# A change to a kernel

A Trainium2 kernel in raw Bass. Each change is traced through the code before it is run; then its result is given, and at the end why.

## The inputs

From the reference program:

~~~python
D_MODEL = 1024
BATCH = 1
SEQ = 1024
DEPTH = 2
DEC_BATCH = 8
DEC_SEQ = 4
PAST_LEN = 4096
PAGE_SIZE = 128
N_HEADS = 8
HEAD_DIM = 64
N_KV_HEADS = 2
GROUP = N_HEADS // N_KV_HEADS
ATTN_W = N_HEADS * HEAD_DIM
KV_W = N_KV_HEADS * HEAD_DIM
CONV_W = D_MODEL - ATTN_W
CONV_K = 3
WINDOW = 128
BLOCK = 128
W_BUF = min(WINDOW, PAST_LEN)
ROPE_THETA = 10000.0
PLE_DIM = 256
EPS = 1e-6
SCALE = HEAD_DIM ** -0.5
NEG = -1e30
IN_W = 2 * ATTN_W + 2 * KV_W + 4 * CONV_W
SPLITS = (ATTN_W, ATTN_W + KV_W, ATTN_W + 2 * KV_W, 2 * ATTN_W + 2 * KV_W,
          2 * ATTN_W + 2 * KV_W + CONV_W, 2 * ATTN_W + 2 * KV_W + 2 * CONV_W,
          2 * ATTN_W + 2 * KV_W + 3 * CONV_W)
kernel_name = "hymba_swa_sink_shortconv_ple_step"
_drawn_inputs = setup_inputs
def setup_inputs(seed: int = 0) -> dict:
    key = jax.random.key(seed)
    ks = jax.random.split(key, 18)
    f32 = jnp.float32
    n = lambda k, s, sc: jax.random.normal(k, s, f32) * sc
    return {
        "x_prompt": n(ks[0], (BATCH, SEQ, D_MODEL), 1.0),
        "x_sample": n(ks[1], (DEC_BATCH, DEC_SEQ, D_MODEL), 1.0),
        "cache_k": n(ks[2], (DEPTH, DEC_BATCH, W_BUF, N_KV_HEADS, HEAD_DIM), 1.0),
        "cache_v": n(ks[3], (DEPTH, DEC_BATCH, W_BUF, N_KV_HEADS, HEAD_DIM), 1.0),
        "state_conv": n(ks[4], (DEPTH, DEC_BATCH, CONV_K - 1, CONV_W), 1.0),
        "p_prompt": n(ks[5], (DEPTH, BATCH, SEQ, PLE_DIM), 1.0),
        "p_sample": n(ks[6], (DEPTH, DEC_BATCH, DEC_SEQ, PLE_DIM), 1.0),
        "g_norm": 1.0 + n(ks[7], (DEPTH, D_MODEL), 0.05),
        "w_in": n(ks[8], (DEPTH, D_MODEL, IN_W), D_MODEL ** -0.5),
        "sinks": n(ks[9], (DEPTH, N_HEADS), 0.5),
        "conv_w": n(ks[10], (DEPTH, CONV_K, CONV_W), CONV_K ** -0.5),
        "w_out": n(ks[11], (DEPTH, D_MODEL, D_MODEL), D_MODEL ** -0.5),
        "w_pg": n(ks[12], (DEPTH, D_MODEL, D_MODEL), D_MODEL ** -0.5),
        "w_pp": n(ks[13], (DEPTH, PLE_DIM, D_MODEL), PLE_DIM ** -0.5),
        "g_final": 1.0 + n(ks[14], (D_MODEL,), 0.05),
    }
def setup_inputs(seed=0):
    import zlib
    import numpy as np
    out = dict(_drawn_inputs(seed))
    spreads = {}
    factors = {'sinks': 8.0}
    for name, (base, spread) in spreads.items():
        noise = np.random.default_rng([zlib.crc32(name.encode()), seed]).standard_normal(out[name].shape)
        drawn = base * np.exp(spread * noise) if base else spread * noise
        out[name] = __import__('jax').numpy.asarray(drawn.astype(out[name].dtype))
    for name, factor in factors.items():
        out[name] = (out[name] * factor).astype(out[name].dtype)
    return out
~~~

## The kernel

This version passes the check below. Parts that the changes do not touch are left out, as marked.

~~~python
from contextlib import ExitStack
import concourse.bass as bass
from concourse import mybir
F32 = mybir.dt.float32
F32R = mybir.dt.float32r
U32 = mybir.dt.uint32
ALU = mybir.AluOpType
ACT = mybir.ActivationFunctionType
AX = mybir.AxisListType
P = 128
NEG = -1e30
EPS = 1e-6
def hybrid_trunk(nc, x_prompt, x_sample, cache_k, cache_v, state_conv, p_prompt, p_sample, g_norm, w_in,
# ... lines 14 to 16 left out
    DEPTH, D = g_norm.shape
    SEQ = x_prompt.shape[1]
    DB, DS, _ = x_sample.shape
    NS = DB * DS
    T = SEQ + NS
    KT = D // P
    NCH = 3
    CH = T // NCH
    NB = SEQ // P
    PLE = p_prompt.shape[3]
    KP = PLE // P
    HD = cache_k.shape[4]
    H = sinks.shape[1]
    G = H // 2
# ... lines 31 to 34 left out
    LASTB = T - P
    assert T == NCH * CH and CH <= 512 and KT == 8 and HD == 64 and WB == P and G == 4 and CW == 4 * P
# ... lines 37 to 39 left out
    A_TILES = [("k", 0, C_K)] + [("q", t, C_Q) for t in range(4)] + [("v", 0, C_V)]
    for j in range(4):
        A_TILES += [("cg", j, C_CG), ("hc", j, C_HC), ("gc", j, C_GC), ("bg", j, C_BG)]
    A_TILES += [("ga", t, C_GA) for t in range(4)]
    NA = len(A_TILES)
# ... lines 45 to 51 stand in the diff
    P_LOADS, P_TURNS = (1, 4, 6), (2, 4, 6)
    def start_of(u):
        return AT0 + 12 * u // 5
    def at_slot(slot, **after):
        return [u for u in range(2 * NB) for d in after.values() if start_of(u) + d == slot]
# ... lines 57 to 62 left out
    def loads_of(w):
# ... lines 64 to 66 left out
        return 3 if f < NA + KT else 2
    def loaded_count(w):
        return 16 * sum(loads_of(i) for i in range(w % 2, w + 1, 2))
    def last_group(w):
        l, f = divmod(w, FT)
        if f < NA + KT:
            return l * GROUPS + NCH * f + NCH - 1
        return l * GROUPS + A_SLOTS + B_SLOTS + 2 * (NCH * (f - NA - KT) + NCH) - 1
    def uses(bank, g):
        return (g + 3 - bank) // 4
    def gates(l, kind, j, c):
        return l * B_SLOTS + (0 if kind == "gc" else 4 * NCH) + NCH * j + c + 1
# ... lines 79 to 83 left out
    with ExitStack() as ctx:
        at = [nc.sbuf_base + (-nc.sbuf_base) % 32]
        def place(name, shape, dtype, offset=None):
            n = 4
            for s in shape[1:]:
                n *= s
            if offset is None:
                offset = at[0]
# ... lines 92 to 103 stand in the diff
            vc.append(place(f"vc{i}", [P, DB, P], F32, lo + 4 * T + 8192)[0])
            pw.append(place(f"pw{i}", [P, 2, 8, P], F32R, lo + 4 * T + 4096)[0])
            if i == 0:
                xfin, _ = place("xfin", [P, KT, T], F32, off)
                ynat, _ = place("ynat", [P, 2, D], F32, lo)
            else:
                xnat, _ = place("xnat", [P, NB + 1, D], F32, off)
        stage, _ = place("stage", [P, 2, KT + KP, P], F32)
        ws, _ = place("ws", [P, 2, 2, KT + KP, P], F32R)
        kT, off = place("kT", [P, T], F32)
        vsb, _ = place("vsb", [P, NB // 2, 2, 2, HD], F32R)
        vsmp, _ = place("vsmp", [P, P], F32)
        cosT, cos_at = place("cosT", [P, T], F32)
        sinT, _ = place("sinT", [P, T], F32)
        qst, _ = place("qst", [P, 2, G, P], F32R, cos_at)
        kst, _ = place("kst", [P, 2, 2, 2 * P], F32R, cos_at + 2 * G * P * 4)
        pT, _ = place("pT", [P, 2, KP, T], F32R, off)
        rb, _ = place("rb", [P, T], F32)
        up, off = place("up", [P, 2 + SEQ], F32)
        vraw, _ = place("vraw", [P, T], F32, off)
        us, _ = place("us", [P, DB, 2 + DS], F32)
        acc, _ = place("acc", [P, T], F32, off)
# ... lines 126 to 132 left out
        vlast, _ = place("vlast", [P, P], F32)
        ident, _ = place("ident", [P, P], F32)
        ones, _ = place("ones", [P, P], F32)
# ... lines 136 to 138 left out
        gT, _ = place("gT", [P, DEPTH + 1, KT], F32)
# ... lines 140 to 144 left out
        nr, _ = place("nr", [P, 7, NB + 1], F32)
# ... lines 146 to 153 left out
        ytmp = yc[:, 0:T].rearrange("p (c n) -> p c n", c=NCH)
# ... lines 155 to 157 left out
        ring = psum("ring", [P, 4, 512])
# ... lines 159 to 162 left out
        x_turns = [aux[:, 0:2, :], aux[:, 2:4, :], ring[:, 2:4, :]]
        y_turns = [pS] + [ring[:, i:i + 2, :].rearrange("p a n -> p (a n)") for i in (0, 2)]
        y_turns.append(aux[:, 2:4, :].rearrange("p a n -> p (a n)"))
# ... lines 166 to 168 left out
        Y_AT = (0, 3, 0, 1, 2, 0, 1, 2, 0)
        def y_part(b):
            return [p for p, (a, z) in enumerate(PARTS) if a <= b < z][0]
        def y_of(b):
            return ynat[:, b, :] if b < 2 else xnat[:, b, :]
        def y_stored(b):
# ... lines 175 to 184 stand in the diff
            tail_ready tail_turned tail_taken tail_out p_in p_turned2 p_hi p_lo pad_ready
            gf_in y_scaled y_turned y_ready0 y_ready1 y_out cache_out dve_step pool_step""".split()
        S = {n: ctx.enter_context(nc.semaphore(n)) for n in names}
        const_made, consts_in = S["const_made"], S["consts_in"]
# ... lines 189 to 194 stand in the diff
            return slice(c * CH, (c + 1) * CH)
        def xblock(b):
            return (b * P, P) if b < NB else (SEQ, NS)
        block = ctx.enter_context(nc.Block())
        @block.sync
        def _(sp):
            for l in range(DEPTH):
                for f in range(FT):
# ... lines 203 to 209 stand in the diff
                        sp.wait_ge(w_lo, w - 1)
                        sp.wait_ge(w_hi, w - 1)
                    if f < NA:
                        kind, j, c0 = A_TILES[f]
                        src = w_in[l].rearrange("(k p) n -> p k n", p=P)
                        if kind in ("q", "ga"):
                            for i in range(2):
                                c = c0 + (j + 4 * i) * HD
                                sp.dma_start(stage[:, s, 0:KT, i * HD:(i + 1) * HD],
                                             src[:, :, c:c + HD]).then_inc(loaded[s], 16)
                        else:
                            c = c0 + j * P
                            sp.dma_start(stage[:, s, 0:KT, :], src[:, :, c:c + P]).then_inc(loaded[s], 16)
                    elif f < NA + KT:
# ... lines 224 to 230 left out
                    else:
                        c = (f - NA - KT) * P
                        sp.dma_start(stage[:, s, 0:KT, :], w_pg[l, :, c:c + P]
                                     .rearrange("(t p) n -> p t n", p=P)).then_inc(loaded[s], 16)
                        sp.dma_start(stage[:, s, KT:KT + KP, :], w_pp[l, :, c:c + P]
                                     .rearrange("(t p) n -> p t n", p=P)).then_inc(loaded[s], 16)
                    if w == 2:
                        with nc.allow_non_contiguous_dma("a few small vectors, one value to a partition"):
                            for i in range(DEPTH):
                                for r in range(3):
                                    sp.dma_start(cwT[:, i, r, :], conv_w[i, r].rearrange("(k p) -> p k", p=P))\
                                      .then_inc(consts_in, 16)
                                sp.dma_start(sink[:, i, :], sinks[i:i + 1, :].to_broadcast([P, H])).then_inc(consts_in, 16)
                            sp.dma_start(dmask[:], decode_mask).then_inc(consts_in, 16)
                            sp.dma_start(gT[:, DEPTH, :], g_final.rearrange("(k p) -> p k", p=P)).then_inc(S["gf_in"], 16)
                    if f == (1 if l else 2):
                        if l == 0:
                            sp.wait_ge(S["x_turned"], NB + 1)
# ... lines 249 to 252 left out
                        sp.dma_start(cosT[:], rope_cos).then_inc(S["tables_in"], 16)
                        sp.dma_start(sinT[:], rope_sin).then_inc(S["tables_in"], 16)
                        sp.dma_start(comb[0:2 * DB, :, :].rearrange("p a n -> p (a n)"),
                                     state_conv[l].rearrange("b r n -> (b r) n")).then_inc(S["sc_in"], 16)
                        sp.dma_start(kside, cache_k[l].rearrange("b k g d -> k b (g d)")).then_inc(S["kc_in"], 16)
# ... lines 258 to 275 left out
            for b in range(NB + 1):
# ... lines 277 to 279 left out
                else:
                    sp.dma_start(y_sample.rearrange("b s d -> (b s) d"), xnat[P - NS:P, b, :]).then_inc(S["y_out"], 16)
# ... lines 282 to 285 left out
        def _(pool):
            pool.memset(ident[:], 0.0).then_inc(S["pool_step"], 1)
            pool.memset(prev_mask[:], 1.0).then_inc(S["pool_step"], 1)
            pool.wait_ge(S["pool_step"], 2)
            pool.affine_select(out=ident[:], in_=ident[:], compare_op=ALU.not_equal, fill=1.0, base=0,
                               pattern=[[-1, P]], channel_multiplier=1).then_inc(const_made, 1)
            pool.affine_select(out=prev_mask[:], in_=prev_mask[:], compare_op=ALU.is_gt, fill=0.0, base=0,
                               pattern=[[1, P]], channel_multiplier=-1).then_inc(const_made, 1)
# ... lines 294 to 300 stand in the diff
                cur, prev = dict(compare_op=ALU.is_ge, channel_multiplier=-1), dict(compare_op=ALU.is_gt, channel_multiplier=1)
                for part, ready in enumerate((S["ph_done"], S["pl_done"])):
                    own = slice(4 * part, 4 * part + 4)
                    pool.wait_ge(ready, l * 2 * NB + u + 1)
                    pool.affine_select(out=halves[:, 0, own], in_=halves[:, 1, own], fill=0.0, base=0,
# ... lines 306 to 314 left out
            for l in range(DEPTH):
                for f in range(FT):
                    w = l * FT + f
                    s, n = w % 2, KT if f < NA + KT else KT + KP
                    pool.wait_ge(loaded[s], loaded_count(w))
                    if f < NA:
                        for k in range(0, n, 2):
                            part = stage[:, s, k:k + 2, :]
                            scaled = nc.gpsimd.tensor_tensor(part, part, gT[:, l, k:k + 2].rearrange("p (k a) -> p k a", a=1)
                                                             .to_broadcast([P, 2, P]), ALU.mult)
                        scaled.then_inc(w_scaled, 1)
                    masks(l, f, (1, 2, 3))
                    pool.wait_ge(w_hi, w + 1)
                    for k in range(0, n, 2):
                        rest = nc.gpsimd.tensor_tensor(ws[:, s, 1, k:k + 2, :], stage[:, s, k:k + 2, :],
                                                       ws[:, s, 0, k:k + 2, :].bitcast(F32), ALU.subtract)
# ... lines 331 to 342 stand in the diff
                        mm = nc.tensor.matmul(out, ws[:, w % 2, wp, kw, :], x[:, xp, kx, cs],
                                              start=(i == 0 and wp == 0 and xp == 0), stop=(i == n - 1 and wp == 1))
                mm.then_inc(group_done, 1)
            def scores(l, u):
# ... lines 347 to 357 left out
            def turn(l, u):
                pe.wait_ge(S["probs_ready"], count(l, u) + 1)
                pe.wait_ge(S["pl_done"], l * 2 * NB + u)
                for t in range(4):
                    mm = nc.tensor.transpose(pT1[:, t * P:(t + 1) * P], combs[u % 2][:, t, :], ident[:])
# ... lines 363 to 378 left out
            def decode_cache(l):
                mx = 1 - l % 2
                pe.wait_ge(S["q_packed"], l + 1)
                pe.wait_ge(S["kc_taken"], l + 1)
                pe.wait_ge(S["v_taken"], 2 * (l + 1))
                pe.wait_ge(S["v_lo"], 2 * (l + 1))
# ... lines 385 to 389 left out
            def decode_scores(l, g):
                rows = slice(g * HD, (g + 1) * HD)
# ... lines 392 to 405 left out
            def decode_pv(l, g):
                rows = slice(g * HD, (g + 1) * HD)
                pe.wait_ge(S["pt_taken"], 4 * l + 2 * (g + 1))
                pe.wait_ge(S["o_taken"], l * (2 * NB + 1))
                pe.wait_ge(S["sc_taken"], l + 1)
# ... lines 411 to 433 left out
            def turn_y(b):
                t0 = b * P if b < NB else LASTB
                pe.wait_ge(S["y_scaled"], B_SLOTS - 2 + y_part(b))
                last = [i for i in range(b) if Y_AT[i] == Y_AT[b]]
                if last:
                    pe.wait_ge(*y_stored(last[-1]))
                elif Y_AT[b] in (1, 2):
                    for i in (2 * Y_AT[b] - 2, 2 * Y_AT[b] - 1):
                        pe.wait_ge(free[i], uses(i, DEPTH * GROUPS))
                for k in range(KT):
                    mm = nc.tensor.transpose(y_turns[Y_AT[b]][:, k * P:(k + 1) * P], xfin[:, k, t0:t0 + P], ident[:])
                mm.then_inc(S["y_turned"], 1)
            def broadcast(l):
                pe.wait_ge(S["diag_done"], l + 1)
                for b in range(NB):
                    mm = nc.tensor.matmul(pS[:, b * P:(b + 1) * P], ones[:], diag[:, b, :], start=True, stop=True)
                    if b == 3:
                        mm.then_inc(S["bcast_done"], 1)
                mm = nc.tensor.matmul(pO[:, 0:P], ones[:], diag[:, NB, :], start=True, stop=True)
                mm.then_inc(S["bcast_done"], 1)
            def turn_x(b):
                n = xblock(b)[1]
                pe.wait_ge(x_in[b], 16)
                if b >= 3:
                    pe.wait_ge(S["x_lo"], b - 2)
                for k in range(KT):
                    mm = nc.tensor.transpose(x_turns[b % 3][:, k // 4, (k % 4) * P:(k % 4) * P + n],
# ... lines 461 to 466 stand in the diff
                g0 = l * GROUPS
                for f in range(NA):
# ... lines 469 to 483 stand in the diff
                            broadcast(l)
                        if s == KC_TURN:
                            pe.wait_ge(S["kc_in"], 16 * (l + 1))
                            pe.wait_ge(S["rb_done"], 3 * (l + 1))
                            for b in range(DB):
                                mm = nc.tensor.transpose(pS[:, b * P:(b + 1) * P], kside[:, b, :], ident[:])
                            mm.then_inc(S["kc_turned"], 1)
                        if s == SC_TURN:
                            pe.wait_ge(S["sc_in"], 16 * (l + 1))
                            for j in range(4):
                                mm = nc.tensor.transpose(pO[:, j * 2 * DB:(j + 1) * 2 * DB], comb[0:2 * DB, j, :],
                                                         ident[0:2 * DB, 0:2 * DB])
                            mm.then_inc(S["sc_turned"], 1)
                        if s == V_TURN:
                            for g in range(g0 + 15, g0 + 18):
                                pe.wait_ge(free[g % 4], uses(g % 4, g + 1))
                            pe.wait_ge(S["kc_taken"], l + 1)
                            pe.wait_ge(S["sc_taken"], l + 1)
                            for b in range(NB):
                                nc.tensor.transpose(pS[:, b * P:(b + 1) * P], vraw[:, b * P:(b + 1) * P], ident[:])
                            mm = nc.tensor.transpose(pO[0:NS, 0:P], vraw[:, SEQ:T], ident[:])
                            mm.then_inc(S["v_turned"], 1)
# ... lines 506 to 528 left out
                for f in range(KT):
                    w = l * FT + NA + f
                    pe.wait_ge(w_lo, w + 1)
                    for c in range(NCH):
                        waits = None
                        if f == 0:
                            waits = lambda i, c=c: (S["mix_split"], l * B_SLOTS + NCH * i + c + 1)
                        group(g0 + NCH * f + c, w, mx, [(k, k) for k in (4, 5, 6, 7, 0, 1, 2, 3)], cols(c), waits)
# ... lines 537 to 551 left out
                for f in range(KT):
                    w = l * FT + NA + KT + f
                    pe.wait_ge(w_lo, w + 1)
                    for c in range(NCH):
# ... lines 556 to 560 left out
                        waits = None
                        if f == 0:
                            waits = lambda i, c=c: (S["mid_split"], l * B_SLOTS + NCH * i + c + 1)
                        group(g0 + 2 * s + 1, w, xa, [(k, k) for k in range(KT)], cols(c), waits)
# ... lines 565 to 579 left out
        def _(sc):
            def split_weights(w):
                f = w % FT
                n = KT if f < NA + KT else KT + KP
                if f < NA:
                    sc.wait_ge(w_scaled, (w // FT) * NA + f + 1)
                else:
                    sc.wait_ge(loaded[w % 2], loaded_count(w))
                if w >= 2:
                    sc.wait_ge(group_done, last_group(w - 2) + 1)
                    sc.wait_ge(w_lo, w - 1)
                nc.scalar.activation(ws[:, w % 2, 0, 0:n, :], stage[:, w % 2, 0:n, :], ACT.Copy).then_inc(w_hi, 1)
            def bank(g):
                sc.wait_ge(group_done, g + 1)
                return ring[:, g % 4, 0:CH]
# ... lines 595 to 610 stand in the diff
                t0, n = xblock(b)
                sc.wait_ge(S["x_turned"], b + 1)
                src = x_turns[b % 3].rearrange("p a (k n) -> p (a k) n", n=P)[:, :, 0:n]
# ... lines 614 to 623 stand in the diff
                nc.scalar.activation(nr[:, 1, bs], nr[:, 0, bs], ACT.Sqrt).then_inc(S["root_done"], 1)
            def y_evict(b):
                sc.wait_ge(S["y_turned"], b + 1)
                sc.wait_ge(S["r_done"], 1 + y_part(b))
                nc.scalar.activation(y_of(b), y_turns[Y_AT[b]], ACT.Copy, scale=nr[:, 5, b:b + 1])\
                  .then_inc(y_ready[1], 1)
            sums = 0
            for l in range(DEPTH):
                xa, mx = act[l % 2], act[1 - l % 2]
                m = 1 - l % 2
                g0 = l * GROUPS
                for s in range(A_SLOTS):
                    f, c = s // NCH, s % NCH
                    w = l * FT + f
                    kind, j, _ = A_TILES[f]
                    g = g0 + s
                    freed = (free[g % 4], uses(g % 4, g + 1))
                    if c == 0 and w >= 1:
                        split_weights(w + 1)
# ... lines 643 to 649 left out
                    for u in at_slot(s, split=-3):
                        b, gg = u // 2, u % 2
                        own, other = slice(gg * HD, (gg + 1) * HD), slice((1 - gg) * HD, (2 - gg) * HD)
                        if u < 2:
                            sc.wait_ge(S["roped"], 5 * (l + 1))
                        else:
                            sc.wait_ge(S["scores_done"], count(l, u - 2) + 1)
                        tok = slice(b * P, (b + 1) * P)
                        key = slice(b % 2 * P, (b % 2 + 1) * P)
                        nc.scalar.activation(qst[own, gg, :, :], raw[m][own, :, tok], ACT.Copy).then_inc(S["qk_hi"], 1)
                        nc.scalar.activation(kst[own, gg, 0, key], kT[own, tok], ACT.Copy).then_inc(S["qk_hi"], 1)
                        nc.scalar.activation(kst[other, gg, 0, key], kT[own, tok], ACT.Copy).then_inc(S["qk_hi"], 1)
# ... lines 662 to 670 stand in the diff
                        sc.wait_ge(S["bcast_done"], 2 * l + 2)
                        nc.scalar.activation(rb[:, 512:SEQ], pS[:, 512:SEQ], ACT.Copy).then_inc(S["rb_done"], 1)
                        nc.scalar.activation(rb[:, SEQ:T], pO[:, P - NS:P], ACT.Copy).then_inc(S["rb_done"], 1)
                    if s == V_TURN:
                        sc.wait_ge(S["v_turned"], l + 1)
                        src = pS.rearrange("p (b g d) -> p b g d", g=2, d=HD)
                        nc.scalar.activation(vsa[m][:, :, :, 0, :], src[:, 0:NB // 2], ACT.Copy).then_inc(S["v_hi"], 1)
                        nc.scalar.activation(vsb[:, :, :, 0, :], src[:, NB // 2:NB], ACT.Copy).then_inc(S["v_hi"], 1)
                        nc.scalar.activation(vlast[:], pS[:, (NB - 1) * P:NB * P], ACT.Copy).then_inc(S["v_taken"], 1)
                        nc.scalar.activation(vsmp[0:NS, :], pO[0:NS, 0:P], ACT.Copy).then_inc(S["v_taken"], 1)
                    if s == KC_TURN:
                        sc.wait_ge(S["kc_turned"], l + 1)
                        nc.scalar.activation(kcT[m][:], pS.rearrange("p (b n) -> p b n", n=P), ACT.Copy)\
                          .then_inc(S["kc_taken"], 1)
                    if s == SC_TURN:
                        sc.wait_ge(S["sc_turned"], l + 1)
                        nc.scalar.activation(scT[:], pO[:, 0:8 * DB].rearrange("p (j n) -> p j n", j=4), ACT.Copy)\
                          .then_inc(S["sc_taken"], 1)
                    if 1 <= f < 6 and c == 0:
# ... lines 690 to 701 stand in the diff
                            scaled = nc.scalar.activation(combs[u % 2][:, t, :], combs[u % 2][:, t, :], ACT.Copy,
                                                          scale=st[:, 6, t:t + 1])
                        scaled.then_inc(S["probs_ready"], 1)
                    if kind in ("gc", "ga"):
                        sc.wait_ge(*freed)
                        nc.scalar.activation(gate[:, s % 2, :], gate[:, s % 2, :], ACT.Silu).then_inc(S["gate_out"], 1)
                    for gg in decode_at(s, 4):
                        if gg == 1:
                            sc.wait_ge(S["pv_done"], l * NU + 2)
                            nc.scalar.activation(raw[m][:, :, SEQ:T].rearrange("p h (b s) -> p b h s", s=DS),
                                                 pO[:, 0:P].rearrange("p (b h s) -> p b h s", h=G, s=DS), ACT.Copy)\
                              .then_inc(S["o_taken"], 1)
                    for u in at_slot(s, pv=6):
# ... lines 715 to 717 left out
                        nc.scalar.activation(ot[own, :], pO[other, :], ACT.Copy).then_inc(S["o_shifted"], 1)
                    for u in at_slot(s, turn=4):
                        sc.wait_ge(S["p_turned"], count(l, u) + 1)
                        sc.wait_ge(S["pv_done"], count(l, u))
                        dst = pw[m][:, 0 if u < 2 else 1, 0:4, :].rearrange("p a n -> p (a n)")
                        nc.scalar.activation(dst, pT1, ACT.Copy).then_inc(S["ph_done"], 1)
                    for u in at_slot(s, cur=0):
                        b = u // 2
                        sc.wait_ge(S["scores_done"], count(l, u) + 1)
                        nc.scalar.activation(combs[u % 2], pS4[:, :, b % 2 * P:(b % 2 + 1) * P], ACT.Copy).then_inc(S["cur_taken"], 1)
# ... lines 728 to 733 left out
                    for gg in decode_at(s, 0):
                        sc.wait_ge(S["dcache_done"], l + 1)
                        src = pS[:, 0:2 * P].rearrange("p (b g n) -> p g b n", g=2, n=G * DS)[:, gg]
# ... lines 737 to 740 left out
                    if s == TAILS:
                        sc.wait_ge(S["tail_turned"], l + 1)
                        ctail = comb[:].rearrange("p a n -> p (a n)")[0:2 + NS, :]
                        nc.scalar.activation(ctail, pS[0:2 + NS, 0:512], ACT.Copy).then_inc(S["tail_taken"], 1)
                        nc.scalar.activation(ptcp[:, 0, 0:P], pS[:, 512:512 + P], ACT.Copy).then_inc(S["tail_taken"], 1)
# ... lines 746 to 754 left out
                        sc.dma_start(new_v_prompt[l, 0].rearrange("k g d -> k (g d)"), vlast[:]).then_inc(out, 16)
# ... lines 756 to 763 left out
                for s in range(B_SLOTS):
# ... lines 765 to 769 left out
                    if c == 0 and f in P_TURNS:
# ... lines 771 to 775 left out
                        nc.scalar.activation(pT[:, 0, :, t0:t0 + n], pS.rearrange("p (k n) -> p k n", k=KP)[:, :, 0:n],
                                             ACT.Copy).then_inc(S["p_hi"], 1)
                g0 += B_SLOTS
                for s in range(B_SLOTS):
# ... lines 780 to 787 left out
                    src = bank(g)
                    if s >= 2:
                        sc.wait_ge(free[(g - 5) % 4], uses((g - 5) % 4, g - 4))
                    nc.scalar.activation(gate[:, s % 2, :], src, ACT.Sigmoid).then_inc(free[g % 4], 1)
                    if l == DEPTH - 1 and s == B_SLOTS - 1:
                        y_root(1)
                    if l < DEPTH - 1:
                        sums += 1
                        high(mx[:, 0, f, cols(c)], s, (S["sum_ready"], sums))
                        last = tmp[:, s % 2, :]
                    else:
                        sc.wait_ge(S["out_split"], l * B_SLOTS + s + 1)
                        last = xfin[:, f, cols(c)]
# ... lines 801 to 804 left out
                    if l == DEPTH - 1:
                        if s == 0:
                            sc.wait_ge(S["gf_in"], 16)
                        nc.scalar.activation(last, last, ACT.Copy, scale=gT[:, DEPTH, f:f + 1]).then_inc(S["y_scaled"], 1)
# ... lines 809 to 813 left out
        def _(ve):
            V = nc.vector
            steps = [0]
            def link(ins):
                steps[0] += 1
                ins.then_inc(S["dve_step"], 1)
                ve.wait_ge(S["dve_step"], steps[0])
            def mean(n, sums, bs=slice(0, NB + 1)):
                V.tensor_scalar(nr[:, 0, bs], sums, 1.0 / D, EPS, ALU.mult, ALU.add).then_inc(S["mean_done"], 1)
            def norm_scale(n, bs=slice(0, NB + 1)):
# ... lines 824 to 827 left out
                last = V.scalar_tensor_tensor(nr[:, 5, bs], nr[:, 4, bs], 1.5, nr[:, 2, bs], ALU.add, ALU.mult)
                if n < DEPTH:
                    link(last)
                else:
                    last.then_inc(S["r_done"], 1)
                    ve.wait_ge(S["r_done"], n - DEPTH + 1)
            def bank(g):
                ve.wait_ge(group_done, g + 1)
                return ring[:, g % 4, 0:CH]
            highs = [0]
            def low(x, t, c, s, done):
                dst, hi = x[:, 1, t, cols(c)], x[:, 0, t, cols(c)]
                highs[0] += 1
                ve.wait_ge(S["hi_out"], highs[0])
                V.tensor_tensor(dst, tmp[:, s % 2, :], hi.bitcast(F32), ALU.subtract).then_inc(done, 1)
            ve.wait_ge(const_made, 5)
            for b in range(NB + 1):
                t0, n = xblock(b)
                ve.wait_ge(S["x_hi"], b + 1)
                src = x_turns[b % 3].rearrange("p a (k n) -> p (a k) n", n=P)[:, :, 0:n]
                V.tensor_tensor(act[0][:, 1, :, t0:t0 + n], src, act[0][:, 0, :, t0:t0 + n].bitcast(F32),
                                ALU.subtract).then_inc(S["x_lo"], 1)
            def add_squares(l, s):
# ... lines 851 to 858 left out
                V.tensor_tensor(acc[:, cols(c)], acc[:, cols(c)], ytmp[:, c, :], ALU.add).then_inc(S["acc_done"], 1)
            def scale_y(b):
                ve.wait_ge(S["y_turned"], b + 1)
                V.tensor_scalar(y_of(b), y_turns[Y_AT[b]], nr[:, 5, b:b + 1], None, ALU.mult).then_inc(y_ready[0], 1)
            def y_norm(part):
# ... lines 864 to 866 left out
                V.scalar_tensor_tensor(nr[:, 0, bs], pT1[:, REST + bs.start:REST + bs.stop], 1.0 / D, nr[:, 4, bs],
                                       ALU.mult, ALU.add).then_inc(S["mean_done"], 1)
                norm_scale(DEPTH + part, bs)
            for l in range(DEPTH):
                xa, mx = act[l % 2], act[1 - l % 2]
                m = 1 - l % 2
                g0 = l * GROUPS
# ... lines 874 to 876 left out
                else:
                    ve.wait_ge(S["x_sq"], NB + 1)
                    mean(l, nr[:, 6, :])
                norm_scale(l)
                V.tensor_tensor(diag[:], ident[:].rearrange("p (a n) -> p a n", a=1).to_broadcast([P, NB + 1, P]),
                                     nr[:, 5, :].rearrange("p (b a) -> p b a", a=1).to_broadcast([P, NB + 1, P]),
                                     ALU.mult).then_inc(S["diag_done"], 1)
                if l == 0:
                    ve.wait_ge(consts_in, CONSTS)
# ... lines 886 to 892 left out
                def behind(s):
# ... lines 894 to 897 left out
                    kind, j, _ = A_TILES[(s - 1) // NCH]
# ... lines 899 to 902 left out
                    elif kind == "gc":
                        ve.wait_ge(S["gate_out"], gates(l, kind, j, c))
                        link(V.tensor_tensor(ytmp[:, c, :], ytmp[:, c, :], gt, ALU.mult))
                    elif kind == "ga":
                        ve.wait_ge(S["gate_out"], gates(l, kind, j, c))
                        ve.wait_ge(S["o_taken"], owned(l, c))
                        V.tensor_tensor(tmp[:, s % 2, :], gt, raw[m][:, j, cols(c)], ALU.mult).then_inc(S["sum_ready"], 1)
# ... lines 910 to 914 left out
                def decode_divide(l, g):
# ... lines 916 to 919 left out
                    V.tensor_scalar(flat, flat, st[:, 6, 0:1], None, ALU.mult).then_inc(S["probs_ready"], 1)
                def scores_of(l, u):
# ... lines 922 to 930 left out
                    V.scalar_tensor_tensor(st[:, 1, :], st[:, 0, :], -SCALE, nsink[:, l, gg * G:(gg + 1) * G],
                                           ALU.mult, ALU.min).then_inc(S["negm_done"], 1)
# ... lines 933 to 935 left out
                def decode_scores_of(l, gg):
# ... lines 937 to 939 left out
                    V.tensor_tensor(flat, pS[:, 512:512 + P + NS], dmask[:, 0:P + NS], ALU.add).then_inc(S["scores_taken"], 1)
                    ve.wait_ge(S["scores_taken"], U + 1)
                    link(V.tensor_reduce(st[:, 0, 0:1], flat, AX.X, ALU.max))
                    V.scalar_tensor_tensor(st[:, 1, 0:1], st[:, 0, 0:1], -SCALE, nsink[:, l, H + gg:H + gg + 1],
                                           ALU.mult, ALU.min).then_inc(S["negm_done"], 1)
# ... lines 945 to 947 left out
                def split_low(l, u):
# ... lines 949 to 955 left out
                    for half in (own, other):
                        V.tensor_tensor(kst[half, gg, 1, key], kT[own, tok],
# ... lines 958 to 965 left out
                def take_o(l, u):
# ... lines 967 to 969 left out
                    V.tensor_tensor(raw[m][own, :, b * P:(b + 1) * P], pO[own, :].rearrange("p (t n) -> p t n", t=4),
                                    ot[own, :].rearrange("p (t n) -> p t n", t=4), ALU.add).then_inc(S["o_taken"], 1)
                for s in range(A_SLOTS):
                    f, c = s // NCH, s % NCH
                    kind, j, _ = A_TILES[f]
# ... lines 975 to 977 left out
                        decode_divide(l, gg)
                    for u in at_slot(s, norm=2):
                        divide(l, u)
                    for u in at_slot(s, o=7):
# ... lines 982 to 995 stand in the diff
                        t = tmp[:, s % 2, :]
                        V.tensor_tensor(t, src, r, ALU.mult).then_inc(fr, 1)
                    elif kind == "gc":
                        V.tensor_tensor(gate[:, s % 2, :], src, r, ALU.mult).then_inc(fr, 1)
                    elif kind == "bg":
# ... lines 1001 to 1014 stand in the diff
                        for gg in range(2):
                            own = slice(gg * HD, (gg + 1) * HD)
                            packed = V.tensor_copy(qps[m][own, gg],
                                                   raw[m][own, :, SEQ:T].rearrange("p h (b s) -> p b h s", s=DS))
                        packed.then_inc(S["q_packed"], 1)
                    if s == V_TURN:
                        src = pS.rearrange("p (b g d) -> p b g d", g=2, d=HD)
                        for i, half in enumerate((vsa[m], vsb)):
                            ve.wait_ge(S["v_hi"], 2 * l + i + 1)
                            if i == 0:
                                ve.wait_ge(S["v_taken"], 2 * (l + 1))
                            V.tensor_tensor(half[:, :, :, 1, :], src[:, i * NB // 2:(i + 1) * NB // 2],
                                            half[:, :, :, 0, :].bitcast(F32), ALU.subtract).then_inc(S["v_lo"], 1)
                        link(V.memset(up[:, 0:2], 0.0))
# ... lines 1029 to 1036 left out
                    if kind == "hc":
                        ve.wait_ge(fr, uses(g % 4, g + 1))
                        ve.wait_ge(free[(g - NCH) % 4], uses((g - NCH) % 4, g - NCH + 1))
                        n = min(CH, SEQ - c * CH)
                        link(V.tensor_tensor(up[:, 2 + c * CH:2 + c * CH + n], t[:, 0:n], ytmp[:, c, 0:n], ALU.mult))
# ... lines 1042 to 1046 left out
                    if kind == "gc":
                        if c == 0:
                            if j == 0:
                                ve.wait_ge(S["sc_taken"], l + 1)
# ... lines 1051 to 1070 left out
                for s in range(B_SLOTS):
# ... lines 1072 to 1076 left out
                    V.tensor_tensor(t, bank(g), xa[:, 0, f, cols(c)].bitcast(F32), ALU.add).then_inc(free[g % 4], 1)
                    ve.wait_ge(free[g % 4], uses(g % 4, g + 1))
                    V.tensor_tensor(t, t, xa[:, 1, f, cols(c)].bitcast(F32), ALU.add).then_inc(S["sum_ready"], 1)
# ... lines 1080 to 1087 left out
                for s in range(B_SLOTS):
# ... lines 1089 to 1101 left out
                    src = bank(g)
                    ve.wait_ge(free[(g + 1) % 4], uses((g + 1) % 4, g + 2))
                    V.tensor_tensor(t, src, gate[:, s % 2, :], ALU.mult).then_inc(free[g % 4], 1)
                    ve.wait_ge(free[g % 4], uses(g % 4, g + 1))
                    if l < DEPTH - 1:
                        link(V.tensor_tensor(t, t, xa[:, 0, f, cols(c)].bitcast(F32), ALU.add))
                        V.tensor_tensor(t, t, xa[:, 1, f, cols(c)].bitcast(F32), ALU.add).then_inc(S["sum_ready"], 1)
                    else:
                        V.tensor_tensor(x, x, t, ALU.add).then_inc(S["out_split"], 1)
# ... lines 1111 to 1134 left out
def kernel(**inputs):
# ... lines 1136 to 1141 left out
    def give(name, a):
        arrays[f"in_{name}_dram"] = a
        args.append(nc.dram_tensor(f"in_{name}_dram", a.shape, _mybir.dt.from_np(a.dtype), kind="ExternalInput").ap())
# ... lines 1145 to 1156 left out
    for i, s in enumerate(outs):
        args.append(nc.dram_tensor(f"out_{i}_dram", s, f32, kind="ExternalOutput").ap())
# ... lines 1159 to 1161 left out
~~~

## The check

Each version is built for the chip and then run in the instruction-level simulator with its race detector on. The run must end, and the outputs must be finite and agree with the reference within bounds. A version can fail by a data race, a semaphore race, a deadlock, NaN or inf, wrong values, a read of memory that it has not written, or a refusal by the build. The simulator fills memory that was never written with NaN and refuses most reads of bytes that still belong to an earlier tile.

## Change 1, to the kernel above

~~~diff
--- before.py
+++ after.py
@@ -45,7 +45,11 @@
     A_SLOTS, B_SLOTS = NCH * NA, NCH * KT
     GROUPS = A_SLOTS + B_SLOTS + 2 * B_SLOTS
     FT = NA + 2 * KT
-    BCAST, KC_TURN, SC_TURN, QPACK, V_TURN = (3, 2), 7, 8, 17, 19
+    BCAST, KC_TURN, SC_TURN, QPACK, V_TURN = (6, 2), 9, 10, 17, 19
+    R_TABLES, ROPES = 7, (8, 9, 11, 13, 16)
+    X_FIRST, X_INSIDE = 4, {0: {3: 4, 6: 5}, 1: {2: 6, 4: 7, 6: 8}}
+    X_SQUARES = {0: (NB, 3), 2: (4,), 3: (5,), 4: (6,), 5: (7,)}
+    ROOT = (5, 0)
     D0, AT0 = 20, 26
     TAILS = 70
     NU = 2 * NB + 2
@@ -92,12 +96,14 @@
                 at[0] += n + (-n) % 32
             return nc.alloc_sbuf_tensor_at(name, shape, dtype, offset=offset), offset
         act, raw, rot, qps, vsa, kcT, vc, pw = [], [], [], [], [], [], [], []
+        rotq = []
         for i in range(2):
             a, off = place(f"act{i}", [P, 2, KT, T], F32R)
             lo = off + KT * T * 4
             act.append(a)
             raw.append(place(f"raw{i}", [P, 4, T], F32, off)[0])
             rot.append(place(f"rot{i}", [P, T], F32, lo)[0])
+            rotq.append(place(f"rotq{i}", [P, 4, T], F32, lo + 4 * 4 * T)[0])
             qps.append(place(f"qp{i}", [P, 2, DB, G, DS], F32, lo)[0])
             vsa.append(place(f"vsa{i}", [P, NB // 2, 2, 2, HD], F32R, lo + 4 * T)[0])
             kcT.append(place(f"kcT{i}", [P, DB, P], F32, lo + 4 * T + 4096)[0])
@@ -175,10 +181,10 @@
             e = 0 if b in Y_OF[0] else 1
             return y_ready[e], Y_OF[e].index(b) + 1
         pS4 = pS.rearrange("p (h n) -> p h n", h=4)
-        names = """const_made g_in consts_in x_turned x_hi x_sq x_lo
+        names = """const_made g_in g_turned g_ready consts_in x_turned x_hi x_sq x_lo
             loaded0 loaded1 w_scaled w_hi w_lo w_used group_done free0 free1 free2 free3
             ss_done mean_done root_done r_done diag_done bcast_done rb_done
-            rot_in roped tables_in v_turned v_hi v_taken v_lo kc_in kc_turned kc_taken sc_in sc_turned sc_taken
+            rot_in0 rot_in1 rot_in2 rot_in3 rot_in4 roped tables_in v_turned v_hi v_taken v_lo kc_in kc_turned kc_taken sc_in sc_turned sc_taken
             vc_in q_packed cur_taken qk_hi qk_lo scores_done scores_taken negm_done exp_done probs_ready inverse_ready
             p_turned pt_taken ph_done pl_done masked pv_done o_shifted o_taken dcache_done dcache_taken
             gate_out sum_ready hi_out mix_split mid_split out_split sig_out sq_out acc_done
@@ -189,6 +195,7 @@
         loaded = [S["loaded0"], S["loaded1"]]
         free = [S[f"free{i}"] for i in range(4)]
         y_ready = [S["y_ready0"], S["y_ready1"]]
+        rot_in = [S[f"rot_in{i}"] for i in range(5)]
         x_in = [ctx.enter_context(nc.semaphore(f"x_in{b}")) for b in range(NB + 1)]
         group_done, w_hi, w_lo, w_used, w_scaled = (S[n] for n in ("group_done", "w_hi", "w_lo", "w_used", "w_scaled"))
         def cols(c):
@@ -203,7 +210,7 @@
                     w = l * FT + f
                     s = w % 2
                     if w == 1:
-                        for b in range(0, NB, 2):
+                        for b in range(NB):
                             sp.dma_start(xnat[:, b, :], x_prompt[0, b * P:(b + 1) * P, :]).then_inc(x_in[b], 16)
                         sp.dma_start(xnat[P - NS:P, NB, :], x_sample.rearrange("b s d -> (b s) d")).then_inc(x_in[NB], 16)
                     if w >= 2:
@@ -294,7 +301,7 @@
             pool.memset(ones[:], 1.0).then_inc(const_made, 1)
             pool.memset(neg[:], NEG).then_inc(const_made, 1)
             pool.memset(nr[:, 6, NB:NB + 1], 1.0).then_inc(const_made, 1)
-            pool.wait_ge(S["g_in"], 16)
+            pool.wait_ge(S["g_ready"], 1)
             def mask(l, u):
                 n = 3 * (l * (2 * NB - 2) + u - 2)
                 halves = pw[1 - l % 2]
@@ -331,12 +338,14 @@
                     rest.then_inc(w_lo, 1)
         @block.tensor
         def _(pe):
-            def group(g, w, x, tiles, cs, waits=None, last=None):
+            def group(g, w, x, tiles, cs, waits=None, inside=None):
                 out = ring[:, g % 4, 0:CH]
                 if g >= 4:
                     pe.wait_ge(free[g % 4], g // 4)
                 n = len(tiles)
                 for i, (kw, kx) in enumerate(tiles):
+                    if inside and i in inside:
+                        turn_x(inside[i])
                     if waits:
                         pe.wait_ge(*waits(i))
                     for wp, xp in ((0, 0), (0, 1), (1, 0)):
@@ -461,6 +470,9 @@
                                              xnat[P - n:P, b, k * P:(k + 1) * P], ident[P - n:P, P - n:P])
                 mm.then_inc(S["x_turned"], 1)
             pe.wait_ge(const_made, 5)
+            pe.wait_ge(S["g_in"], 16)
+            rows = DEPTH * KT
+            nc.tensor.transpose(ring[:, 1, 0:rows], vlast[0:rows, :], ident[0:rows, 0:rows]).then_inc(S["g_turned"], 1)
             for l in range(DEPTH):
                 xa, mx = act[l % 2], act[1 - l % 2]
                 m = 1 - l % 2
@@ -469,15 +481,17 @@
                     w = l * FT + f
                     for c in range(NCH):
                         s = NCH * f + c
+                        inside = None
                         if l == 0 and f == 0:
-                            for b in range(3 * c + 3 if c else 0, min(3 * c + 6, NB + 1)):
+                            for b in range(X_FIRST if c == 0 else 0):
                                 turn_x(b)
                             pe.wait_ge(S["x_lo"], 3 * c + 3)
+                            inside = X_INSIDE.get(c)
                         pe.wait_ge(w_lo, w + 1)
                         waits = None
                         if l and f == 0:
                             waits = lambda i, c=c: (S["out_split"], (l - 1) * B_SLOTS + NCH * i + c + 1)
-                        group(g0 + s, w, xa, [(k, k) for k in range(KT)], cols(c), waits)
+                        group(g0 + s, w, xa, [(k, k) for k in range(KT)], cols(c), waits, inside)
                         if s == 0 and l:
                             norm_sums(l * NSQ)
                         if s == BCAST[min(l, 1)]:
@@ -595,16 +609,18 @@
             def high(dst, s, ready):
                 sc.wait_ge(*ready)
                 nc.scalar.activation(dst, tmp[:, s % 2, :], ACT.Copy).then_inc(S["hi_out"], 1)
-            with nc.allow_non_contiguous_dma("a few small vectors, one value to a partition"):
-                sc.dma_start(gT[:, 0:DEPTH, :], g_norm.rearrange("l (k p) -> p l k", p=P)).then_inc(S["g_in"], 16)
-                for b in range(1, NB, 2):
-                    sc.dma_start(xnat[:, b, :], x_prompt[0, b * P:(b + 1) * P, :]).then_inc(x_in[b], 16)
+            sc.dma_start(vlast[0:DEPTH * KT, :], g_norm.rearrange("l (k p) -> (l k) p", p=P)).then_inc(S["g_in"], 16)
+            sc.wait_ge(const_made, 5)
+            nc.scalar.activation(nr[:, 1, 0:1], ones[:, 0:1], ACT.Sqrt)
+            sc.wait_ge(S["g_turned"], 1)
+            nc.scalar.activation(gT[:, 0:DEPTH, :].rearrange("p l k -> p (l k)"), ring[:, 1, 0:DEPTH * KT], ACT.Copy)\
+              .then_inc(S["g_ready"], 1)
+            squared = [0]
             def square_x(b):
                 r0 = P - xblock(b)[1]
-                if b == NB:
-                    sc.wait_ge(const_made, 5)
-                if b:
-                    sc.wait_ge(S["x_sq"], b)
+                squared[0] += 1
+                if squared[0] > 1:
+                    sc.wait_ge(S["x_sq"], squared[0] - 1)
                 nc.scalar.activation(diag[r0:P, 0:KT, :].rearrange("p a n -> p (a n)"), xnat[r0:P, b, :], ACT.Square,
                                      accum_out=nr[r0:P, 6, b:b + 1]).then_inc(S["x_sq"], 1)
             for b in range(NB + 1):
@@ -614,10 +630,9 @@
                 nc.scalar.activation(act[0][:, 0, :, t0:t0 + n], src, ACT.Copy).then_inc(S["x_hi"], 1)
                 if b == 0:
                     split_weights(0)
-                for i in {3: (0,), 4: (1, 2), 5: (3,), 6: (4,), 7: (5,), NB: range(6, NB + 1)}.get(b, ()):
+                for i in {3: (0, 1), 5: (2,)}.get(b, ()):
                     square_x(i)
-                if b == 6:
-                    split_weights(1)
+            split_weights(1)
             def y_root(part):
                 bs = slice(*PARTS[part])
                 sc.wait_ge(S["mean_done"], DEPTH + 1 + part)
@@ -662,9 +677,15 @@
                     if s and A_TILES[(s - 1) // NCH][0] == "ga":
                         sums += 1
                         high(mx[:, 0, A_TILES[(s - 1) // NCH][1], cols((s - 1) % NCH)], s, (S["sum_ready"], sums))
-                    if s == 0:
+                    if l == 0:
+                        for b in X_SQUARES.get(s, ()):
+                            square_x(b)
+                    if s == ROOT[min(l, 1)]:
                         sc.wait_ge(S["mean_done"], l + 1)
                         nc.scalar.activation(nr[:, 1, :], nr[:, 0, :], ACT.Sqrt).then_inc(S["root_done"], 1)
+                    if kind in ("k", "q"):
+                        dst = kT[:, cols(c)] if kind == "k" else raw[m][:, j, cols(c)]
+                        nc.scalar.activation(dst, bank(g), ACT.Copy).then_inc(free[g % 4], 1)
                     if s == BCAST[min(l, 1)]:
                         sc.wait_ge(S["bcast_done"], 2 * l + 1)
                         nc.scalar.activation(rb[:, 0:512], pS[:, 0:512], ACT.Copy).then_inc(S["rb_done"], 1)
@@ -690,12 +711,11 @@
                         i = f - 1
                         for h in range(g - NCH, g):
                             sc.wait_ge(free[h % 4], uses(h % 4, h + 1))
-                        sc.wait_ge(S["roped"], 5 * l + i)
                         src = kT[:] if i == 0 else raw[m][:, i - 1, :]
                         for a in range(4):
                             o = a ^ 1
-                            sc.dma_start(rot[m][32 * a:32 * a + 32, :], src[32 * o:32 * o + 32, :])\
-                              .then_inc(S["rot_in"], 16)
+                            dst = rot[m][32 * a:32 * a + 32, :] if i == 0 else rotq[m][32 * a:32 * a + 32, i - 1, :]
+                            sc.dma_start(dst, src[32 * o:32 * o + 32, :]).then_inc(rot_in[i], 16)
                     for u in at_slot(s, norm=2):
                         sc.wait_ge(S["inverse_ready"], l * 2 * NB + u + 1)
                         for t in range(4):
@@ -982,14 +1002,11 @@
                         take_o(l, u)
                     behind(s)
                     g = g0 + s
-                    src = bank(g)
+                    src = None if kind in ("k", "q") else bank(g)
                     r = rb[:, cols(c)]
-                    if s < 2:
-                        ve.wait_ge(S["rb_done"], 3 * l + (1, 3)[s])
                     fr = free[g % 4]
-                    if kind in ("v", "k", "q"):
-                        dst = {"v": vraw[:, cols(c)], "k": kT[:, cols(c)], "q": raw[m][:, j, cols(c)]}[kind]
-                        V.tensor_tensor(dst, src, r, ALU.mult).then_inc(fr, 1)
+                    if kind == "v":
+                        V.tensor_tensor(vraw[:, cols(c)], src, r, ALU.mult).then_inc(fr, 1)
                     elif kind == "cg":
                         V.tensor_tensor(ytmp[:, c, :], src, r, ALU.mult).then_inc(fr, 1)
                     elif kind == "hc":
@@ -1001,14 +1018,21 @@
                         V.tensor_tensor(tmp[:, s % 2, :], src, ytmp[:, c, :], ALU.mult).then_inc(fr, 1)
                     elif kind == "ga":
                         V.tensor_tensor(gate[:, s % 2, :], src, r, ALU.mult).then_inc(fr, 1)
-                    if 1 <= f < 6 and c == 1:
-                        i = f - 1
+                    if s == R_TABLES:
+                        ve.wait_ge(S["rb_done"], 3 * (l + 1))
+                        ve.wait_ge(S["tables_in"], 32 * (l + 1))
+                        link(V.tensor_tensor(sinT[:], sinT[:], rb[:], ALU.mult))
+                        link(V.tensor_tensor(cosT[:], cosT[:], rb[:], ALU.mult))
+                    if s in ROPES:
+                        i = ROPES.index(s)
                         x = kT[:] if i == 0 else raw[m][:, i - 1, :]
-                        ve.wait_ge(S["tables_in"], 32 * (l + 1))
-                        ve.wait_ge(S["rot_in"], 64 * (5 * l + i + 1))
-                        link(V.tensor_tensor(rot[m][:], rot[m][:], sinT[:], ALU.mult))
+                        turned = rot[m][:] if i == 0 else rotq[m][:, i - 1, :]
+                        ve.wait_ge(rot_in[i], 64 * (l + 1))
+                        link(V.tensor_tensor(turned, turned, sinT[:], ALU.mult))
+                        for h in range(g0 + NCH * i, g0 + NCH * i + NCH):
+                            ve.wait_ge(free[h % 4], uses(h % 4, h + 1))
                         link(V.tensor_tensor(x, x, cosT[:], ALU.mult))
-                        V.tensor_tensor(x, x, rot[m][:], ALU.add).then_inc(S["roped"], 1)
+                        V.tensor_tensor(x, x, turned, ALU.add).then_inc(S["roped"], 1)
                     if s == QPACK:
                         ve.wait_ge(S["roped"], 5 * (l + 1))
                         link(V.memset(qps[m][:], 0.0))
~~~

### Trace

1. Hunks in diff order.
 - Constants: BCAST (3,2)→(6,2), KC_TURN 7→9, SC_TURN 8→10; new R_TABLES, ROPES, X_FIRST, X_INSIDE, X_SQUARES, ROOT.
 - `rotq{i}` [P,4,T] at lo+16T inside each act buffer.
 - Semaphores: g_turned, g_ready added; rot_in split into five.
 - SP loads all eight prompt blocks.
 - Pool waits g_ready instead of g_in.
 - PE: `group` takes `inside`; g_norm rows in vlast are transposed into ring bank 1; turn_x calls move into groups 0 and 1.
 - Scalar: g_norm load, Sqrt warm-up, copy to gT; squares reordered; `split_weights(1)` later; k/q evicted by scalar into kT/raw; rot DMAs to rot/rotq.
 - Vector: k/q eviction and the early rb_done wait removed; cosT/sinT multiplied by rb at s=7; ropes at s=8, 9, 11, 13, 16.

2. rotq space. A row is 4T = 4224 B; an act half is 8 rows. rotq begins at lo+16896 and takes 16896, ending exactly at the end of act. Neighbours: rot and qps in row 0, vsa at lo+4224, kcT at +8320, vc at +12416 ending +16512, pw at +8320 ending +16512. None reach 16896. xnat on act1 is 36864 B against a 33792 B half, so it enters lo by 3072 B, under rot1 only. No overlap with rotq.

3. g_norm path. The DMA fills vlast[0:16]; PE waits `const_made` 5 and `g_in` 16, transposes [16,128] to ring[:,1,0:16] (F32 in, F32 out); scalar waits g_turned and writes gT columns 0 to 15, then g_ready. Is bank 1 safe from group 1, which has no free wait for g<4? Group 1 follows w_lo≥1, which follows Pool's w_scaled, which follows g_ready. The scalar read is therefore finished. vlast is next written at V_TURN. `const_made` reaches 5 from two affine_selects, ones, neg and nr, all before Pool's new wait, so no cycle. The warm-up reads ones after that wait and writes nr[:,1,0:1], rewritten by the later Sqrt after mean_done. ScalarE is a strict FIFO per the Trainium skill's TensorE page, and the x_sq waits lie between.

4. Start-up loop, deadlock question. PE turns blocks 0 to 3 (block 3 waits x_lo 1), then waits x_lo 3. Group 0 covers columns 0 to 351, blocks 0 to 2. At i=3 it turns 4 (x_lo 2), at i=6 it turns 5 (x_lo 3). Group 1 waits x_lo 6 and covers columns to 703, blocks to 5; it turns 6, 7, 8 (x_lo 4, 5, 6). Group 2 waits x_lo 9. Scalar's x loop needs x_turned up to 9, which needs only groups 0 and 1 with weight 0; `split_weights(0)` is at b==0. `split_weights(1)` after the loop is first needed by group 3. No cycle.
 Banks: blocks 2, 5, 8 use ring[2:4], while groups 0 and 1 use banks 0 and 1; group 2 takes bank 2 after x_lo 9. A transpose in another bank does not clear the open group's bits, since the zero region is one bank by quadrants (the Trainium skill's PSUM page).

5. Squares. Order 0, 1, 2, then 8, 3 at s=0, 4 at s=2, 5, 6, 7 at s=3, 4, 5: nine in all. `squared[0]` gives each a wait for the previous count. Vector's `x_sq` NB+1 = 9 is met at s=5, before the ROOT wait in the same slot. Vector then makes diag; PE broadcasts after group 6, whose bank 2 was freed by scalar at s=2. Scalar at s=6 evicts group 6 before waiting bcast_done. No cycle.

6. raw1 over xnat, the tightest overlap. raw1 is 16896 B over xnat blocks 0 to 3 and part of 4. Scalar's q writes start at s=3, bytes 0 on. Has xnat been read? PE's turns all precede group 2 and scalar waits group_done 4. At s=3 square_x(5) runs before the q copy and waits x_sq 6, which covers blocks 0, 1, 2, 8, 3, 4. All blocks under raw1 are finished. rot1 overlies block 8: its DMA at s=3 comes after the same wait. Closed by `sc.wait_ge(S["x_sq"], squared[0] - 1)`.

7. Layer 1: raw0 lies on act0 hi, rot0/rotq0 on act0 lo. The last layer-0 readers of act0 precede the out_split increments; group c=2 of layer 1 waits out_split up to 24, and scalar at s=3 waits for group_done past it. The kT write at s=0 falls on the old pT, read by layer 0's matmuls, which complete in order before that group_done. No fault.

8. free semaphores. Groups 0 to 14 of a layer are freed by scalar, 15 to 101 by vector. Could increments of two engines cross? Group 15 in bank 3 starts only after free[3]≥3 (groups 3, 7, 11), and vector waits group_done 16 before freeing it. Group 16 waits free[0]≥4. Each bank's increments are serial through PE, so `uses` keeps its meaning.

9. Rotation. DMA i is issued by scalar at s=3(i+1) after waiting free for its three groups, whose copies precede it. It posts 4·16 = 64 on its own rot_in[i]; the vector wait is 64(l+1). The previous `roped` wait protected the one rot buffer; each i now has its own. Vector ropes at 8, 9, 11, 13, 16 against DMAs at scalar slots 3, 6, 9, 12, 15. Scalar before s=15 needs no vector work beyond the layer's norm. x is overwritten only after rot_in[i], hence after the DMA read it, and after the free waits.

10. Values. The raw k is rotated unscaled, then x·cos·rb + turned·sin·rb; rb depends on the token column only, so the result equals roping the scaled x. cosT and sinT are reloaded each layer, with tables_in 32(l+1) awaited before scaling, so rb does not accumulate. The links order the scaling before the first rope. v and later kinds use rb after s=7's `rb_done` wait on the same queue.

11. rotq against later writers. mx lo rows 4 to 7 take the conv results, whose gc/bg tiles start at f=8 (s≥24), written by vector after QPACK's roped wait; rotq's last read is at s=16. qps over rot is memset at s=17 after that wait.

12. pS and pO. KC_TURN at 9 waits rb_done 3(l+1), so pS and pO have been read; SC_TURN at 10 follows on PE. Scalar reaches both slots later than s=6. In layer 1 BCAST stays 2 and ROOT 0: scalar waits mean_done at s=0 while PE runs group 0 and norm_sums, neither needing that eviction. SP's waits at the tables load (249 to 252) and the places of diag, kside and comb are left out; the printed x_turned wait can be met without SP's next weights.

13. Weighing. No fault follows from the printed lines. The riskiest new access is scalar's q copy over xnat, closed by the x_sq chain and group_done; next is the moved turn_x, closed by the x_lo counts. The left-out aliases are the remaining doubt. The forecast is that the version passes.

Verdict before the run: it passes the check (chance of passing: 88 in 100).

### Result

The version passed the check.

## Why change 1 passed

A near version failed with a data race:

~~~text
RaceCondition: Single-core race (core 0)
READ(xnat_69) without proper synchronization with prior op WRITE(rot1_62) that updates rot_in to 64, but this READ only waited on rot_in >= 0. The prior op is SDMA packets on HWDGE queue of Activation (qActDynamicHW) engines 0,1,2,3,4,5,6,7,8,9,10,11,12,13,14,15 (#4 on engine 0).
Prior Instruction I-9699 : ACT DMACopy out=[dt.float32@rot1_62_set+101376:[[1056, 32], [1, 1056]]] in=[dt.float32@kT_72_set+67584:[[1056, 32], [1, 1056]]] queue=qActDynamicHW mode=Copy oob_is_err=True cce_op=AluOpType.bypass single_packet=False ant_dge_precooked=False  update:S[rot_in]+=16
[cut]
~~~

From that version to this one (the hunks that bear on the fault; 4 others are left out):

~~~diff
--- before.py
+++ after.py
@@ -49,5 +49,5 @@
     R_TABLES, ROPES = 7, (8, 9, 11, 13, 16)
     X_FIRST, X_INSIDE = 4, {0: {3: 4, 6: 5}, 1: {2: 6, 4: 7, 6: 8}}
-    X_SQUARES = {0: (3, 4), 2: (5,), 3: (6,), 4: (7,), 5: (8,)}
+    X_SQUARES = {0: (NB, 3), 2: (4,), 3: (5,), 4: (6,), 5: (7,)}
     ROOT = (5, 0)
     D0, AT0 = 20, 26
@@ -615,8 +616,10 @@
             nc.scalar.activation(gT[:, 0:DEPTH, :].rearrange("p l k -> p (l k)"), ring[:, 1, 0:DEPTH * KT], ACT.Copy)\
               .then_inc(S["g_ready"], 1)
+            squared = [0]
             def square_x(b):
                 r0 = P - xblock(b)[1]
-                if b:
-                    sc.wait_ge(S["x_sq"], b)
+                squared[0] += 1
+                if squared[0] > 1:
+                    sc.wait_ge(S["x_sq"], squared[0] - 1)
                 nc.scalar.activation(diag[r0:P, 0:KT, :].rearrange("p a n -> p (a n)"), xnat[r0:P, b, :], ACT.Square,
                                      accum_out=nr[r0:P, 6, b:b + 1]).then_inc(S["x_sq"], 1)
~~~

The weakest place is the layer-0 rotation copy. `rot1` starts 33792 B into the buffer that `xnat` shares, and `xnat` block 8 fills bytes 32768 to 36864, so they overlap by 3072 B. Block 8 holds the sample rows in partitions 96 to 127, exactly where the copy with `a` = 3 writes.

`X_SQUARES = {0: (NB, 3), 2: (4,), 3: (5,), 4: (6,), 5: (7,)}` reads block 8 at slot 0. The copy is issued at slot 3. Before it in that slot, `square_x(5)`, the seventh square, runs `sc.wait_ge(S["x_sq"], squared[0] - 1)`, a wait for 6, covering blocks 0, 1, 2, 8, 3 and 4. Blocks 5 to 7 lie at bytes 20480 to 32768, clear of `raw1` (ends at 16896) and of `rot1`.

The near version had `5: (8,)`: block 8 squared at slot 5, two slots after the copy was issued. Its message names I-9699: output offset 101376 = 96·1056 and input offset 67584 = 64·1056, so partitions 96 to 127 filled from 64 to 95. The reader's instruction is cut from the message; the first read of those bytes that the printed lines place after the copy is `square_x(8)`, which waited only on `x_sq`. The deciding rule comes from the code's shared placement and the message: an aliased read by a compute instruction must complete before the overwriting DMA is issued.

On a chip. No chip run of this version is shown, and a pass in the simulator leaves that open.

The trace in hindsight. The forecast was right. Step 6 decided it: it has `rot1` over block 8 and the wait for `x_sq` 6 that covers that block. Step 2 had already counted the 3072 B.

One phrase of step 2 is false: the 3072 B lie not "under rot1 only", since `qp1` also starts at `lo` and takes 1024 B there. Nothing followed from it, because `qps` is first written at slot 17, after the wait for `roped` and so after all nine squares. Step 13 ranked the `q` copy over `xnat` first; the near run shows the rotation copy over block 8 to be the place that broke, closed by the same chain.

The recounts agree: 36864 against 33792, nine squares, `x_lo` 6 and 9, `group_done` 16, and `rotq` from 16896 to the end of the half. Step 12 rested partly on left-out lines for `diag`, `kside`, `comb` and the table-load waits; the pass settles those doubts for the simulator.

To carry over. When work that reads a buffer is postponed into later slots, list every tensor placed over that buffer, in bytes and partitions, and check that each postponed read completes before the first overwriting copy or DMA is issued.
